# A change to a kernel

A Trainium2 kernel in Tile. Each change is traced through the code before it is run; then its result is given, and at the end why.

## The inputs

From the reference program:

~~~python
D_MODEL = 1024
BATCH = 1
SEQ = 512
DEPTH = 1
HEAD_DIM = 64
HEADS_PER_GROUP = 4
ATTN_PAIRS = ((128, 1), (512, 4), (2048, 16))
N_GROUPS = 3
N_ATTN_HEADS = N_GROUPS * HEADS_PER_GROUP
ATTN_WIDTH = N_ATTN_HEADS * HEAD_DIM
ATTN_OUT_WIDTH = HEADS_PER_GROUP * HEAD_DIM
ATTN_BLOCK = 128
ALIBI_MAX_EXP = 8.0
CONF_WIDTH = 768
CONF_KERNEL = 31
SC_WIDTH = 768
SC_KERNEL = 3
N_BRANCHES = 3
D_FF = 2816
FFN_KERNEL = 3
NORM_EPS = 1e-6
IN_WIDTHS = (ATTN_WIDTH, ATTN_WIDTH, ATTN_WIDTH, CONF_WIDTH, CONF_WIDTH, SC_WIDTH, SC_WIDTH, SC_WIDTH, N_BRANCHES * D_MODEL)
IN_WIDTH = 3 * ATTN_WIDTH + 2 * CONF_WIDTH + 3 * SC_WIDTH + N_BRANCHES * D_MODEL
kernel_name = 'hybrid_dilated_attn_conformer_shortconv_block'
_first_inputs = setup_inputs
_narrow_inputs = setup_inputs
~~~

The reference program's inputs, by name, type and shape:

~~~text
x: float32 [1, 512, 1024]
norm1_g: float32 [1, 1024]
w_in: float32 [1, 1024, 9216]
conf_dw_w: float32 [1, 31, 768]
conf_dw_b: float32 [1, 768]
conf_ln_g: float32 [1, 768]
conf_ln_b: float32 [1, 768]
w_conf_out: float32 [1, 768, 1024]
sc_dw_w: float32 [1, 3, 768]
w_sc_out: float32 [1, 768, 1024]
w_attn_out: float32 [1, 256, 1024]
w_o: float32 [1, 1024, 1024]
norm2_g: float32 [1, 1024]
w_up: float32 [1, 1024, 5632]
ffn_dw_w: float32 [1, 3, 5632]
w_down: float32 [1, 2816, 1024]
final_g: float32 [1024]
~~~

## The kernel

This version passes the check below.

~~~python
from collections import deque
from contextlib import ExitStack
import numpy as np
import concourse.bass as bass
import concourse.tile as tile
from concourse import mybir
from concourse._compat import with_exitstack
F32 = mybir.dt.float32
F32R = mybir.dt.float32r
AF = mybir.ActivationFunctionType
ALU = mybir.AluOpType
AX = mybir.AxisListType
P = 128
D = 1024
S = 512
KD = D // P
HEADS = 4
HD = 64
CONF = 768
KC = CONF // P
CONF_K = 31
DFF = 2816
KF = DFF // P
EPS = 1e-6
NEG = -1e30
N_HEADS_ALL = 12
UNIT = 8
N_UNITS = 1280
WARM = 10
EVERY = 1
GAP = 1
BUSY, FREE = 1.9, 3.0
G1, G2 = 0, 8
CW = 16
CB = CW + KC * CONF_K
LG = CB + KC
LB = LG + KC
SW = LB + KC
FW = SW + KC * 3
NPAR = FW + 2 * KF * 3
BRANCHES = (("w_sc_out", 2, KC), ("w_attn_out", 0, 2), ("w_conf_out", 1, KC))
def weight_units():
    aw = CONF // P
    a0, g0 = 18, 18 + aw
    b0, c0, x0 = 30, 36, 42
    gate0 = 48
    u = []
    for j in range(KC):
        for k in range(KD):
            u += [("w_in", k, a0 + j), ("w_in", k, g0 + j)]
    for g in range(3):
        for m in (0, 6):
            for p in range(2):
                u += [("w_in", k, m + 2 * g + p) for k in range(KD)]
        if g == 0:
            for k in range(KD):
                u += [("w_in", k, 12 + p) for p in range(2)]
    for k in range(KD):
        u += [("w_in", k, 14 + p) for p in range(4)]
    for j in range(KC):
        for m in (c0, x0, b0):
            u += [("w_in", k, m + j) for k in range(KD)]
    for name, br, n in BRANCHES:
        for s in range(KD + 1):
            if s < KD:
                u += [("w_in", k, gate0 + br * KD + s) for k in range(KD)]
            if s >= 1:
                u += [(name, k, s - 1) for k in range(n)]
    for j in range(KD):
        u += [("w_o", k, j) for k in range(KD)]
    for j in range(KF):
        for m in (j, KF + j):
            u += [("w_up", k, m) for k in range(KD)]
    for k in range(KF):
        u += [("w_down", k, c) for c in range(KD)]
    assert len(u) == N_UNITS
    return u
def score_bias():
    slopes = np.exp2(-8.0 * np.arange(1, N_HEADS_ALL + 1, dtype=np.float32) / np.float32(N_HEADS_ALL)).astype(np.float32)
    i = np.arange(P)
    out = np.zeros((4, P, 512), np.float32)
    q, k = i[:, None], np.arange(256)[None, :]
    steps = q + P - k
    ok = (steps >= 0) & (steps <= 128)
    for p in range(2):
        for h in range(2):
            b = np.where(ok, -(slopes[2 * p + h] * steps.astype(np.float32)), np.float32(NEG))
            out[p, :, h * 256 : (h + 1) * 256] = b
    s1 = i[:, None] - i[None, :]
    s2 = s1 // 4
    ok1 = (s1 >= 0) & (s1 <= 128)
    ok2 = (s1 >= 0) & (s2 <= 128) & (s1 % 4 == 0)
    for p in range(2):
        for h in range(2):
            b1 = np.where(ok1, -(slopes[4 + 2 * p + h] * (s1 * 4).astype(np.float32)), np.float32(NEG))
            b2 = np.where(ok2, -(slopes[8 + 2 * p + h] * (s2 * 16).astype(np.float32)), np.float32(NEG))
            out[2 + p, :, h * 256 : h * 256 + 128] = b1
            out[2 + p, :, h * 256 + 128 : (h + 1) * 256] = b2
    return out
def selector():
    s = np.zeros((4, 256), np.float32)
    for h in range(4):
        s[h, (h // 2) * 128 + (h % 2) * 64 : (h // 2) * 128 + (h % 2) * 64 + 64] = 1.0
    return s
@with_exitstack
def trunk(ctx: ExitStack, tc: tile.TileContext, xT, wts, par, bias, sel, ident, fg, out):
    nc = tc.nc
    cp = ctx.enter_context(tc.tile_pool(name="cp", bufs=1))
    wp = ctx.enter_context(tc.tile_pool(name="wp", bufs=3))
    tp = ctx.enter_context(tc.tile_pool(name="tp", bufs=62))
    sp = ctx.enter_context(tc.tile_pool(name="sp", bufs=2))
    pp = ctx.enter_context(tc.tile_pool(name="pp", bufs=8, space=bass.MemoryType.PSUM))
    V, A, T = nc.vector, nc.scalar, nc.tensor
    def t512(dt=F32, name="t", w=512):
        return tp.tile([P, w], dt, tag="t", name=name)
    def ps512(name="ps"):
        return pp.tile([P, 512], F32, tag="ps", name=name)
    chunks = {}
    def prep(c, pieces=1, load=True, work=True):
        n = UNIT * P // pieces
        cut = [slice(i * n, (i + 1) * n) for i in range(pieces)]
        if load:
            w32 = wp.tile([P, UNIT * P], F32, tag="w32", name=f"w32_{c}", bufs=4)
            hi = wp.tile([P, UNIT * P], F32R, tag="whi", name=f"whi_{c}", bufs=WB)
            lo = wp.tile([P, UNIT * P], F32R, tag="wlo", name=f"wlo_{c}", bufs=WB)
            for s in cut:
                nc.sync.dma_start(w32[:, s], wts[c][:, s])
            chunks[c] = (hi, lo)
            w32s[c] = w32
        if work:
            hi, lo = chunks[c]
            for s in cut:
                w_split(c, s)
    w32s = {}
    anchor = [None]
    def w_split(c, s):
        hi, lo = (q[:, s] for q in chunks[c])
        A.copy(hi, w32s[c][:, s])
        anchor[0] = V.tensor_tensor(out=lo, in0=w32s[c][:, s], in1=hi.bitcast(F32), op=ALU.subtract).ins
    WB = 4
    AHEAD = 2
    state = {"unit": 0, "prepped": 0}
    def take(n=1):
        u = state["unit"]
        c, o = divmod(u, UNIT)
        assert o + n <= UNIT
        while state["prepped"] <= min(c + AHEAD, N_UNITS // UNIT - 1):
            prep(state["prepped"])
            state["prepped"] += 1
        state["unit"] += n
        hi, lo = chunks[c]
        return hi[:, o * P : (o + n) * P], lo[:, o * P : (o + n) * P]
    def mm3(ps, w, x, first, last):
        T.matmul(ps, w[0], x[0], start=first, stop=False)
        T.matmul(ps, w[0], x[1], start=False, stop=False)
        T.matmul(ps, w[1], x[0], start=False, stop=last)
    ones32 = cp.tile([P, P], F32, name="ones32")
    V.memset(ones32, 1.0)
    ones = cp.tile([P, P], F32R, name="ones")
    A.copy(ones, ones32)
    zero = t512(F32R, "zero")
    V.memset(zero.bitcast(F32), 0.0)
    warm = ps512("warm")
    for _ in range(WARM):
        T.matmul(warm, zero[:, :P], zero, start=True, stop=True)
    par_sb = cp.tile([P, NPAR], F32, name="par_sb")
    def pc(i):
        return par_sb[:, i : i + 1]
    xts = [t512(name=f"xT{k}") for k in range(KD)]
    def load_x(k, eng=nc.sync):
        eng.dma_start(xts[k], xT[k])
    prep(0, 2, work=False)
    load_x(0, nc.scalar)
    nc.scalar.dma_start(par_sb, par)
    load_x(1)
    load_x(2)
    load_x(3)
    prep(1, 1, work=False)
    for k in range(4, KD):
        load_x(k)
    state["prepped"] = 2
    ident_sb = cp.tile([P, P], F32, name="ident_sb")
    nc.sync.dma_start(ident_sb, ident)
    sel32 = cp.tile([4, 256], F32, name="sel32")
    nc.sync.dma_start(sel32, sel)
    sel_sb = cp.tile([4, 256], F32R, name="sel_sb")
    def split(src, name, hi_scale=None):
        hi = t512(F32R, name + "h")
        lo = t512(F32R, name + "l")
        if hi_scale is None:
            A.copy(hi, src)
            V.tensor_tensor(out=lo, in0=src, in1=hi.bitcast(F32), op=ALU.subtract)
        else:
            A.activation(hi, src, AF.Copy, scale=hi_scale)
            V.scalar_tensor_tensor(out=lo, in0=src, scalar=hi_scale, in1=hi.bitcast(F32), op0=ALU.mult, op1=ALU.subtract)
        return hi, lo
    def tt(out, a, b, op):
        V.tensor_tensor(out=out, in0=a, in1=b, op=op)
    def sumup(parts, name):
        acc = t512(name=name + "acc")
        tt(acc, parts[0], parts[1], ALU.add)
        for q in parts[2:]:
            tt(acc, acc, q, ALU.add)
        return split(acc, name + "s")
    def colsum(hi, lo, name):
        ps = ps512(name + "ps")
        T.matmul(ps, ones, hi, start=True, stop=False)
        T.matmul(ps, ones, lo, start=False, stop=True)
        return ps
    def rsqrt_of(ps, n, name):
        a = t512(name=name + "a")
        V.tensor_scalar(out=a, in0=ps, scalar1=1.0 / n, scalar2=EPS, op0=ALU.mult, op1=ALU.add)
        y = t512(name=name + "y")
        A.activation(y, a, AF.Sqrt)
        r = t512(name=name + "r")
        V.reciprocal(out=r, in_=y)
        A.activation(y, r, AF.Square)
        V.scalar_tensor_tensor(out=y, in0=y, scalar=-0.5, in1=a, op0=ALU.mult, op1=ALU.mult)
        V.scalar_tensor_tensor(out=r, in0=y, scalar=1.5, in1=r, op0=ALU.add, op1=ALU.mult)
        return r
    class Queue:
        def __init__(self):
            self.q = deque()
        def add(self, fn, cost=0.7):
            self.q.append((cost, fn))
        credit = 0.0
        def run(self, budget):
            self.credit += budget
            while self.q and self.credit > 0:
                cost, fn = self.q.popleft()
                with tc.issue_after(anchor[0]):
                    fn()
                self.credit -= cost
        def drain(self):
            self.run(1e9)
    due = {}
    now = [0]
    starts = deque()
    def later(n, fn):
        due.setdefault(now[0] + n, []).append(fn)
    def slot():
        now[0] += 1
        for fn in due.pop(now[0], ()):
            fn()
        if starts and now[0] % EVERY == 0:
            starts.popleft()()
        conv.run(BUSY if due else FREE)
    xg = []
    for k in range(KD):
        w_split(k // 4, slice(k % 4 * 256, (k % 4 + 1) * 256))
        xg.append(split(xts[k], f"xg{k}", pc(G1 + k)))
    A.copy(sel_sb, sel32)
    box = {}
    def squares():
        sq = []
        for k in range(KD):
            q = t512(name=f"sq{k}")
            A.activation(q, xts[k], AF.Square)
            sq.append(q)
        return sumup(sq, "n1")
    def hn_of(k):
        def fn():
            y = t512(name=f"hy{k}")
            V.scalar_tensor_tensor(out=y, in0=xts[k], scalar=pc(G1 + k), in1=box["r1"], op0=ALU.mult, op1=ALU.mult)
            hn[k] = split(y, f"hn{k}")
        return fn
    hn = [None] * KD
    conv = Queue()
    apad = []
    cacc = [None] * KC
    def conf_in(j):
        pa, pg = ps512(f"pa{j}"), ps512(f"pg{j}")
        for k in range(KD):
            wa, wg = take(), take()
            mm3(pa, wa, xg[k], k == 0, k == KD - 1)
            mm3(pg, wg, xg[k], k == 0, k == KD - 1)
        return pa, pg
    def conf_gate(j, pa, pg):
        r1 = box["r1"]
        g = t512(name=f"cg{j}")
        tt(g, pg, r1, ALU.mult)
        A.activation(g, g, AF.Sigmoid)
        a = t512(name=f"ca{j}", w=512 + CONF_K - 1)
        V.memset(a[:, : CONF_K - 1], 0.0)
        av = a[:, CONF_K - 1 :]
        tt(av, pa, r1, ALU.mult)
        tt(av, av, g, ALU.mult)
        apad.append(a)
    def conv_tasks(j):
        def first():
            cacc[j] = t512(name=f"cc{j}")
            V.tensor_scalar(out=cacc[j], in0=apad[j][:, 0:512], scalar1=pc(CW + j * CONF_K), scalar2=pc(CB + j), op0=ALU.mult, op1=ALU.add)
        def tap(t):
            return lambda: V.scalar_tensor_tensor(
                out=cacc[j], in0=apad[j][:, t : t + 512], scalar=pc(CW + j * CONF_K + t), in1=cacc[j], op0=ALU.mult, op1=ALU.add
            )
        return [first] + [tap(t) for t in range(1, CONF_K)]
    conf = [None] * KC
    def ln_tasks():
        def mean_sum():
            parts = sumup(cacc, "lm")
            later(2, lambda: mean(parts))
        def mean(parts):
            ps = colsum(*parts, "lm")
            box["mu"] = t512(name="mu")
            A.activation(box["mu"], ps, AF.Copy, scale=1.0 / CONF)
            for i in range(3):
                later(1 + i, lambda i=i: centre(i))
        def centre(i):
            for j in (2 * i, 2 * i + 1):
                tt(cacc[j], cacc[j], box["mu"], ALU.subtract)
                q = t512(name=f"lq{j}")
                A.activation(q, cacc[j], AF.Square)
                box[f"lq{j}"] = q
            if i == 2:
                later(1, var_sum)
        def var_sum():
            parts = sumup([box[f"lq{j}"] for j in range(KC)], "lv")
            later(2, lambda: var(parts))
        def var(parts):
            box["lr"] = rsqrt_of(colsum(*parts, "lv"), CONF, "lv")
            for i in range(3):
                later(1 + i, lambda i=i: done(i))
        def done(i):
            for j in (2 * i, 2 * i + 1):
                tt(cacc[j], cacc[j], box["lr"], ALU.mult)
                y = t512(name=f"cy{j}")
                A.activation(y, cacc[j], AF.Silu, scale=pc(LG + j), bias=pc(LB + j))
                conf[j] = split(y, f"cf{j}")
        conv.add(mean_sum, 5)
    def perm(ap):
        return ap.rearrange("p (i c) -> p c i", c=4)
    def qk_tile(name, permuted):
        ps = ps512(name)
        for k in range(KD):
            mm3(ps, take(), hn[k], k == 0, k == KD - 1)
        hi, lo = t512(F32R, name + "h"), t512(F32R, name + "l")
        if permuted:
            v4 = lambda t: t.rearrange("p (c i) -> p c i", c=4)
            A.copy(v4(hi), perm(ps))
            tt(v4(lo), perm(ps), v4(hi.bitcast(F32)), ALU.subtract)
        else:
            A.copy(hi, ps)
            tt(lo, ps, hi.bitcast(F32), ALU.subtract)
        return hi, lo
    vt = {}
    U = {}
    stats = {}
    def v_tiles(s, n):
        pss = [ps512(f"pv{s}{t}") for t in range(4)]
        for k in range(KD):
            wh, wl = take(n // P)
            for t in range(4):
                if s == 0:
                    xh, xl = (q[:, t * P : (t + 1) * P] for q in hn[k])
                else:
                    xh, xl = (perm(q)[:, t] for q in hn[k])
                o = pss[t][:, :n]
                T.matmul(o, xh, wh, start=k == 0, stop=False)
                T.matmul(o, xl, wh, start=False, stop=False)
                T.matmul(o, xh, wl, start=False, stop=k == KD - 1)
            if k % (2 if s else 4) == 1 and k < KD - 1:
                slot()
        for t in range(4):
            ps = pss[t]
            hi, lo = t512(F32R, f"v{s}{t}h"), t512(F32R, f"v{s}{t}l")
            A.copy(hi[:, :n], ps[:, :n])
            tt(lo[:, :n], ps[:, :n], hi[:, :n].bitcast(F32), ALU.subtract)
            vt[s, t] = (hi, lo)
        slot()
    def block(s, t, p, qk, nm, l):
        n = 128 if (s == 0 and t == 0) else 256
        sc = t512(name=f"sc{s}{t}{p}")
        scv = sc[:, : 2 * n].rearrange("p (h k) -> p h k", h=2)
        bv = bias_sb[2 * s + p].rearrange("p (h k) -> p h k", h=2)[:, :, 256 - n :]
        for h in range(2):
            ps = ps512(f"psc{s}{t}{p}{h}")
            rows = slice(h * HD, (h + 1) * HD)
            qs = slice(t * P, (t + 1) * P)
            ks = slice(max(t - 1, 0) * P, (t + 1) * P) if s == 0 else qs
            for i, (q, k) in enumerate(qk):
                o = ps[:, :n] if s == 0 else ps[:, i * P : (i + 1) * P]
                qh, ql = q[p][0][rows, qs], q[p][1][rows, qs]
                kh, kl = k[p][0][rows, ks], k[p][1][rows, ks]
                T.matmul(o, qh, kh, start=True, stop=False)
                T.matmul(o, qh, kl, start=False, stop=False)
                T.matmul(o, ql, kh, start=False, stop=True)
            V.scalar_tensor_tensor(out=scv[:, h], in0=ps[:, :n], scalar=HD**-0.5, in1=bv[:, h], op0=ALU.mult, op1=ALU.add)
        c0 = t * 4 + p * 2
        V.tensor_reduce(out=nm[:, c0 : c0 + 2], in_=scv, op=ALU.max, axis=AX.X, negate=True)
        for h in range(2):
            A.activation(scv[:, h], scv[:, h], AF.Exp, bias=nm[:, c0 + h : c0 + h + 1], accum_out=l[:, c0 + h : c0 + h + 1])
        later(GAP, lambda: block_t(s, t, p, n, sc, scv))
    def block_t(s, t, p, n, sc, scv):
        pt = ps512(f"pt{s}{t}{p}")
        nb = n // P
        for h in range(2):
            for b in range(nb):
                T.transpose(pt[:, (b * 2 + h) * P : (b * 2 + h + 1) * P], scv[:, h, b * P : (b + 1) * P], ident_sb)
        w = nb * 256
        hi, lo = t512(F32R, f"pth{s}{t}{p}"), t512(F32R, f"ptl{s}{t}{p}")
        A.copy(hi[:, :w], pt[:, :w])
        tt(lo[:, :w], pt[:, :w], hi[:, :w].bitcast(F32), ALU.subtract)
        later(1, lambda: block_v(s, t, p, nb, hi, lo))
    def block_v(s, t, p, nb, hi, lo):
        po = ps512(f"po{s}{t}{p}")
        for b in range(nb):
            if s == 0:
                vv, co = vt[0, max(t - 1, 0) + b], p * P
            else:
                vv, co = vt[1, t], b * 256 + p * P
            vh, vl = (q[:, co : co + P] for q in vv)
            bs = slice(b * 256, (b + 1) * 256)
            T.matmul(po[:, :256], vh, hi[:, bs], start=b == 0, stop=False)
            T.matmul(po[:, :256], vh, lo[:, bs], start=False, stop=False)
            T.matmul(po[:, :256], vl, hi[:, bs], start=False, stop=b == nb - 1)
        for h in range(2):
            rows = slice(h * HD, (h + 1) * HD)
            if s == 0:
                A.copy(U[s, p][rows, t * P : (t + 1) * P], po[rows, h * P : (h + 1) * P])
            else:
                A.copy(perm(U[s, p][rows])[:, t], po[rows, h * P : (h + 1) * P])
        if (s, t, p) == (1, 3, 1):
            later(1, combine_rows)
    def attn_tasks(s, qk):
        nm = sp.tile([P, 16], F32, tag=f"nm{s}", name=f"nm{s}")
        l = sp.tile([P, 16], F32, tag=f"l{s}", name=f"l{s}")
        stats[s] = (nm, l)
        for p in range(2):
            U[s, p] = t512(name=f"U{s}{p}")
        for t in range(4):
            for p in range(2):
                starts.append(lambda t=t, p=p: block(s, t, p, qk, nm, l))
    oT = [None, None]
    def combine_rows():
        rows = {}
        for i, nm in enumerate(("m", "l")):
            for s in range(2):
                ps = ps512(f"st{nm}{s}")
                for t in range(4):
                    T.transpose(ps[0:4, t * P : (t + 1) * P], stats[s][i][:, t * 4 : (t + 1) * 4], ident_sb)
                r = t512(name=f"row{nm}{s}")[0:4]
                if s == 0:
                    A.copy(r, ps[0:4])
                else:
                    A.copy(perm(r), ps[0:4].rearrange("p (c i) -> p c i", c=4))
                rows[nm, s] = r
        mn = t512(name="mn")[0:4]
        tt(mn, rows["m", 0], rows["m", 1], ALU.min)
        e = {}
        den = t512(name="den")[0:4]
        for s in range(2):
            d = rows["m", s]
            tt(d, mn, d, ALU.subtract)
            A.activation(d, d, AF.Exp)
            e[s] = d
            tt(rows["l", s], rows["l", s], d, ALU.mult)
        tt(den, rows["l", 0], rows["l", 1], ALU.add)
        V.reciprocal(out=den, in_=den)
        f = {}
        for s in range(2):
            tt(e[s], e[s], den, ALU.mult)
            hi, lo = t512(F32R, f"fh{s}")[0:4], t512(F32R, f"fl{s}")[0:4]
            A.copy(hi, e[s])
            tt(lo, e[s], hi.bitcast(F32), ALU.subtract)
            f[s] = (hi, lo)
        for p in range(2):
            later(3 + p, lambda p=p: combine_out(f, p))
    def combine_out(f, p):
        if True:
            for s in range(2):
                ps = ps512(f"F{s}{p}")
                T.matmul(ps, sel_sb[:, p * P : (p + 1) * P], f[s][0], start=True, stop=False)
                T.matmul(ps, sel_sb[:, p * P : (p + 1) * P], f[s][1], start=False, stop=True)
                tt(U[s, p], ps, U[s, p], ALU.mult)
            tt(U[0, p], U[0, p], U[1, p], ALU.add)
            oT[p] = split(U[0, p], f"oT{p}")
    short = [None] * KC
    def sc_in(j):
        pt = []
        for n in "cxb":
            ps = ps512(f"p{n}{j}")
            for k in range(KD):
                mm3(ps, take(), hn[k], k == 0, k == KD - 1)
            slot()
            pt.append(ps)
            if n == "c":
                c = t512(name=f"sc_c{j}")
                A.copy(c, ps)
            elif n == "x":
                tt(c, ps, c, ALU.mult)
                y = t512(name=f"sc_y{j}")
                A.activation(y, c, AF.Copy, scale=pc(SW + 3 * j + 2))
                for t in (1, 0):
                    d = 2 - t
                    V.scalar_tensor_tensor(
                        out=y[:, d:], in0=c[:, : 512 - d], scalar=pc(SW + 3 * j + t), in1=y[:, d:], op0=ALU.mult, op1=ALU.add
                    )
            else:
                tt(y, ps, y, ALU.mult)
                short[j] = split(y, f"sh{j}")
    got = {}
    for j in range(KC):
        got[j] = conf_in(j)
        if j == 0:
            parts = squares()
            continue
        if j == 1:
            box["r1"] = rsqrt_of(colsum(*parts, "n1"), D, "n1")
        for i in (0, 1) if j == 1 else (j,):
            conf_gate(i, *got[i])
        if j < 5:
            for k in (2 * j - 2, 2 * j - 1):
                hn_of(k)()
        if j % 2 == 1:
            for a, b in zip(conv_tasks(j - 1), conv_tasks(j)):
                conv.add(a)
                conv.add(b)
        conv.run(2.1)
    ln_tasks()
    bias_sb = []
    for i in range(4):
        t = t512(name=f"bias{i}")
        nc.sync.dma_start(t, bias[i])
        bias_sb.append(t)
    def qk_pair(g):
        out = []
        for m in "qk":
            o = []
            for p in range(2):
                o.append(qk_tile(f"{m}{g}{p}", g > 0))
                slot()
            out.append(o)
        return out
    qk0 = qk_pair(0)
    v_tiles(0, 256)
    attn_tasks(0, [qk0])
    qk12 = [qk_pair(1), qk_pair(2)]
    v_tiles(1, 512)
    attn_tasks(1, qk12)
    for j in range(KC):
        sc_in(j)
    mixed = [None] * KD
    def gate(j, br):
        ps = ps512(f"gt{j}{br}")
        for k in range(KD):
            mm3(ps, take(), hn[k], k == 0, k == KD - 1)
        g = t512(name=f"sg{j}{br}")
        A.activation(g, ps, AF.Sigmoid)
        return g
    def merge(j, br, g):
        ps = ps512(f"mo{j}{br}")
        x = {0: oT, 1: conf, 2: short}[br]
        for k in range(len(x)):
            mm3(ps, take(), x[k], k == 0, k == len(x) - 1)
        tt(g, ps, g, ALU.mult)
        if mixed[j] is None:
            mixed[j] = g
        else:
            tt(mixed[j], mixed[j], g, ALU.add)
        if br == BRANCHES[-1][1]:
            mixed[j] = split(mixed[j], f"mx{j}")
    for _, br, n in BRANCHES:
        if br == 0:
            assert oT[1] is not None
        if br == 1:
            assert conf[-1] is not None
        for s in range(KD + 1):
            if s < KD:
                g = gate(s, br)
                slot()
            if s >= 1:
                merge(s - 1, br, before)
                if n > 2:
                    slot()
            before = g
    assert not due
    xr = []
    for k in range(KD):
        t = t512(name=f"xr{k}")
        nc.sync.dma_start(t, xT[k])
        xr.append(t)
    xg2 = []
    sq2 = []
    x1 = []
    for j in range(KD):
        ps = ps512(f"wo{j}")
        for k in range(KD):
            mm3(ps, take(), mixed[k], k == 0, k == KD - 1)
        tt(xr[j], ps, xr[j], ALU.add)
        x1.append(xr[j])
        xg2.append(split(xr[j], f"xh{j}", pc(G2 + j)))
        q = t512(name=f"s2{j}")
        A.activation(q, xr[j], AF.Square)
        sq2.append(q)
        if j == 1:
            acc2 = t512(name="acc2")
            tt(acc2, sq2[0], sq2[1], ALU.add)
        elif j > 1:
            tt(acc2, acc2, q, ALU.add)
    h2 = [None] * KD
    x1t = [[None, None] for _ in range(4)]
    n2s = split(acc2, "n2s")
    def norm2():
        hi, lo = n2s
        ps = ps512("n2ps")
        T.matmul(ps, ones, hi, start=True, stop=False)
        T.matmul(ps, ones, lo, start=False, stop=True)
        box["r2"] = rsqrt_of(ps, D, "n2")
    def h2_of(k):
        y = t512(name=f"h2y{k}")
        V.scalar_tensor_tensor(out=y, in0=x1[k], scalar=pc(G2 + k), in1=box["r2"], op0=ALU.mult, op1=ALU.mult)
        h2[k] = split(y, f"h2{k}")
    def x1_rows(t, hf):
        ps = ps512(f"xt{t}{hf}")
        for i in range(4):
            T.transpose(ps[:, i * P : (i + 1) * P], x1[hf * 4 + i][:, t * P : (t + 1) * P], ident_sb)
        o = t512(name=f"x1t{t}{hf}")
        A.copy(o, ps)
        x1t[t][hf] = o
    RAW = 3
    ff = [None] * KF
    def up_mm(j, m, x):
        ps = ps512(f"up{m}{j}")
        for k in range(KD):
            mm3(ps, take(), x[k], k == 0, k == KD - 1)
        return ps
    def up_conv(j, m, ps, raw):
        w = FW + 3 * (m * KF + j)
        c = t512(name=f"uc{m}{j}")
        if raw:
            u = t512(name=f"uu{m}{j}")
            tt(u, ps, box["r2"], ALU.mult)
            ps = u
        A.activation(c, ps, AF.Copy, scale=pc(w + 2))
        for t in (1, 0):
            d = 2 - t
            V.scalar_tensor_tensor(out=c[:, d:], in0=ps[:, : 512 - d], scalar=pc(w + t), in1=c[:, d:], op0=ALU.mult, op1=ALU.add)
        return c
    KEEP = 3
    def f_split(k, hf):
        hi = t512(F32R, f"fh{k}{hf}")
        s = slice(hf * 256, (hf + 1) * 256)
        A.copy(hi[:, :256], ff[k][:, s])
        lo = hi[:, 256:]
        tt(lo, ff[k][:, s], hi[:, :256].bitcast(F32), ALU.subtract)
        return hi[:, :256], lo
    order = list(range(KF - 1, KF - 1 - KEEP, -1)) + list(range(KF - KEEP))
    use = [(k, 0) for k in range(KF)] + [(k, 1) for k in order]
    parts = {}
    def f_parts(n):
        for i in range(len(parts), min(n + 3, len(use))):
            parts[i] = f_split(*use[i])
        return parts[n]
    for j in range(KF):
        raw = j < RAW
        pss = []
        for m in range(2):
            pss.append(up_mm(j, m, xg2 if raw else h2))
            if j == m == 0:
                norm2()
        cs = [up_conv(j, m, pss[m], raw) for m in range(2)]
        A.activation(cs[0], cs[0], AF.Silu)
        f = t512(name=f"ff{j}")
        tt(f, cs[0], cs[1], ALU.mult)
        ff[j] = f
        if j == KF - 2:
            f_parts(0)
        if j < RAW:
            for k in range(j * KD // RAW, (j + 1) * KD // RAW):
                h2_of(k)
        elif j < RAW + 8:
            x1_rows((j - RAW) // 2, (j - RAW) % 2)
    fg_sb = [t512(name=f"fg{h}") for h in range(2)]
    for h in range(2):
        nc.sync.dma_start(fg_sb[h], fg[:, h * 512 : (h + 1) * 512].broadcast_to([P, 512]))
    base = state["unit"] // UNIT
    state["unit"] = None
    def wd(k):
        c = base + k
        while state["prepped"] <= min(c + AHEAD, N_UNITS // UNIT - 1):
            prep(state["prepped"])
            state["prepped"] += 1
        return chunks[c]
    def down(ps, f, w, t, first, last, pieces, which):
        fh, fl = (q[:, t * P : (t + 1) * P] for q in f)
        for i in which:
            h, a, n = pieces[i]
            wh, wl = (q[:, h * 512 + a : h * 512 + a + n] for q in w)
            o = ps[i][:, :n]
            T.matmul(o, fh, wh, start=first, stop=False)
            T.matmul(o, fl, wh, start=False, stop=False)
            T.matmul(o, fh, wl, start=False, stop=last)
    def rows_of(t, sums):
        a = sp.tile([P, 1], F32, tag="fa", name=f"fa{t}")
        r = sp.tile([P, 1], F32, tag="fr", name=f"fr{t}")
        z = sp.tile([P, 1], F32, tag="fz", name=f"fz{t}")
        tt(a, sums[0], sums[1], ALU.add)
        for q in sums[2:]:
            tt(a, a, q, ALU.add)
        V.tensor_scalar(out=a, in0=a, scalar1=1.0 / D, scalar2=EPS, op0=ALU.mult, op1=ALU.add)
        A.activation(z, a, AF.Sqrt)
        V.reciprocal(out=r, in_=z)
        tt(z, r, r, ALU.mult)
        V.scalar_tensor_tensor(out=z, in0=z, scalar=-0.5, in1=a, op0=ALU.mult, op1=ALU.mult)
        V.scalar_tensor_tensor(out=r, in0=z, scalar=1.5, in1=r, op0=ALU.add, op1=ALU.mult)
        return r
    HALVES = ((0, 0, 512), (1, 0, 512))
    THIRDS = ((0, 0, 512), (1, 0, 256), (1, 256, 256))
    def residual(t, n, ps, piece):
        h, a, w = piece
        q = x1t[t][h][:, a : a + w]
        tt(q, ps[n][:, :w], q, ALU.add)
        ss = sp.tile([P, 1], F32, tag=f"ss{n}", name=f"ss{t}{n}")
        junk = t512(name=f"jk{t}{n}")
        A.activation(junk[:, :w], q, AF.Square, accum_out=ss)
        return ss
    def finish(t, sums, pieces):
        h = pieces[0][0]
        tt(x1t[t][h], x1t[t][h], fg_sb[h], ALU.mult)
        r = rows_of(t, sums)
        for n, (h, a, w) in enumerate(pieces):
            q, g = x1t[t][h][:, a : a + w], fg_sb[h][:, a : a + w]
            if n == 0:
                A.activation(q, q, AF.Copy, scale=r)
            else:
                V.scalar_tensor_tensor(out=q, in0=q, scalar=r, in1=g, op0=ALU.mult, op1=ALU.mult)
            c = h * 512 + a
            nc.sync.dma_start(out[t * P : (t + 1) * P, c : c + w], q)
    acc = [[ps512(f"dn{t}{h}") for h in range(2)] for t in range(2)]
    for k in range(KF):
        f, w = f_parts(k), wd(k)
        for t in range(2):
            down(acc[t], f, w, t, k == 0, k == KF - 1, HALVES, range(2))
    for t in range(2):
        finish(t, [residual(t, n, acc[t], x) for n, x in enumerate(HALVES)], HALVES)
    acc = [[ps512(f"dn{2 + t}{h}") for h in range(2 + t)] for t in range(2)]
    def again(i):
        if i < KF and i not in done:
            done.add(i)
            prep(base + order[i])
    done = set(range(KEEP))
    tail = []
    for i, k in enumerate(order):
        for n in range(i, i + AHEAD + 1):
            again(n)
        f, w = f_parts(KF + i), chunks[base + k]
        if i < KF - KEEP:
            for t in range(2):
                pieces = THIRDS if t else HALVES
                down(acc[t], f, w, t, i == 0, False, pieces, range(len(pieces)))
        else:
            tail.append((f, w))
    for t in range(2):
        sums = []
        pieces = THIRDS if t else HALVES
        for n, x in enumerate(pieces):
            for i, (f, w) in enumerate(tail):
                down(acc[t], f, w, t, False, i == KEEP - 1, pieces, (n,))
            sums.append(residual(2 + t, n, acc[t], x))
        finish(2 + t, sums, pieces)
def pack_weights(a):
    mats = {n: a[n][0] for n in ("w_in", "w_conf_out", "w_sc_out", "w_attn_out", "w_o", "w_up", "w_down")}
    units = weight_units()
    out = np.empty((N_UNITS // UNIT, P, UNIT, P), np.float32)
    for i, (m, k, c) in enumerate(units):
        out[i // UNIT, :, i % UNIT, :] = mats[m][k * P : (k + 1) * P, c * P : (c + 1) * P]
    return out.reshape(N_UNITS // UNIT, P, UNIT * P)
def pack_params(a):
    def rows(v):
        return np.asarray(v).reshape(-1, P).T
    def taps(w):
        k, c = w.shape
        return np.transpose(w.reshape(k, c // P, P), (2, 1, 0)).reshape(P, -1)
    cols = [
        rows(a["norm1_g"][0]),
        rows(a["norm2_g"][0]),
        taps(a["conf_dw_w"][0]),
        rows(a["conf_dw_b"][0]),
        rows(a["conf_ln_g"][0]),
        rows(a["conf_ln_b"][0]),
        taps(a["sc_dw_w"][0]),
        taps(a["ffn_dw_w"][0]),
    ]
    return np.ascontiguousarray(np.concatenate(cols, axis=1))
def kernel(**inputs):
    import concourse.bacc as bacc
    from concourse.bass_utils import run_bass_kernel_spmd
    a = {k: np.asarray(v) for k, v in inputs.items()}
    arrays = {
        "xT": np.ascontiguousarray(a["x"][0].T).reshape(KD, P, S),
        "wts": pack_weights(a),
        "par": pack_params(a),
        "bias": score_bias(),
        "sel": selector(),
        "ident": np.eye(P, dtype=np.float32),
        "fg": np.ascontiguousarray(a["final_g"]).reshape(1, D),
    }
    nc = bacc.Bacc("TRN2", target_bir_lowering=False, num_devices=1)
    args = [nc.dram_tensor(n, v.shape, F32, kind="ExternalInput").ap() for n, v in arrays.items()]
    out = nc.dram_tensor("out", (S, D), F32, kind="ExternalOutput").ap()
    with tile.TileContext(nc) as tc:
        trunk(tc, *args, out)
    r = run_bass_kernel_spmd(nc, [arrays], core_ids=[0])
    return r.results[0]["out"].reshape(1, S, D)
~~~

## The check

Each version is built for the chip and then run in the instruction-level simulator with its race detector on. The run must end, and the outputs must be finite and agree with the reference within bounds. A version can fail by a data race, a semaphore race, a deadlock, NaN or inf, wrong values, a read of memory that it has not written, or a refusal by the build. The simulator fills memory that was never written with NaN and refuses most reads of bytes that still belong to an earlier tile. Tile gives a tile its slot at its first write; tiles of one tag take their slots in the order in which the code first writes them, while other ready work may be reordered; a deadlock over slots is found when the kernel is built.

## Change 1, to the kernel above

~~~diff
--- before.py
+++ after.py
@@ -28,8 +28,11 @@
 N_UNITS = 1280
 WARM = 10
 EVERY = 1
-GAP = 1
-BUSY, FREE = 1.9, 3.0
+RAW = 3
+KEEP = 3
+CONV = 1.4
+GAP = 2
+BUSY, FREE = 2.2, 3.0
 G1, G2 = 0, 8
 CW = 16
 CB = CW + KC * CONF_K
@@ -107,8 +110,9 @@
     nc = tc.nc
     cp = ctx.enter_context(tc.tile_pool(name="cp", bufs=1))
     wp = ctx.enter_context(tc.tile_pool(name="wp", bufs=3))
-    tp = ctx.enter_context(tc.tile_pool(name="tp", bufs=62))
+    tp = ctx.enter_context(tc.tile_pool(name="tp", bufs=52))
     sp = ctx.enter_context(tc.tile_pool(name="sp", bufs=2))
+    kp = ctx.enter_context(tc.tile_pool(name="kp", bufs=8))
     pp = ctx.enter_context(tc.tile_pool(name="pp", bufs=8, space=bass.MemoryType.PSUM))
     V, A, T = nc.vector, nc.scalar, nc.tensor
     def t512(dt=F32, name="t", w=512):
@@ -116,21 +120,20 @@
     def ps512(name="ps"):
         return pp.tile([P, 512], F32, tag="ps", name=name)
     chunks = {}
-    def prep(c, pieces=1, load=True, work=True):
-        n = UNIT * P // pieces
-        cut = [slice(i * n, (i + 1) * n) for i in range(pieces)]
-        if load:
-            w32 = wp.tile([P, UNIT * P], F32, tag="w32", name=f"w32_{c}", bufs=4)
+    def prep(c, load=((0, UNIT * P),), work=True):
+        if c not in chunks:
+            w32s[c] = wp.tile([P, UNIT * P], F32, tag="w32", name=f"w32_{c}", bufs=4)
             hi = wp.tile([P, UNIT * P], F32R, tag="whi", name=f"whi_{c}", bufs=WB)
             lo = wp.tile([P, UNIT * P], F32R, tag="wlo", name=f"wlo_{c}", bufs=WB)
-            for s in cut:
-                nc.sync.dma_start(w32[:, s], wts[c][:, s])
             chunks[c] = (hi, lo)
-            w32s[c] = w32
+        for a, b in load:
+            nc.sync.dma_start(w32s[c][:, a:b], wts[c][:, a:b])
         if work:
-            hi, lo = chunks[c]
-            for s in cut:
-                w_split(c, s)
+            with ExitStack() as order:
+                if c == 2:
+                    for q in last:
+                        order.enter_context(tc.issue_after(q))
+                w_split(c, slice(0, UNIT * P))
     w32s = {}
     anchor = [None]
     def w_split(c, s):
@@ -167,32 +170,31 @@
     def pc(i):
         return par_sb[:, i : i + 1]
     xts = [t512(name=f"xT{k}") for k in range(KD)]
-    def load_x(k, eng=nc.sync):
-        eng.dma_start(xts[k], xT[k])
-    prep(0, 2, work=False)
-    load_x(0, nc.scalar)
-    nc.scalar.dma_start(par_sb, par)
-    load_x(1)
-    load_x(2)
-    load_x(3)
-    prep(1, 1, work=False)
-    for k in range(4, KD):
-        load_x(k)
+    prep(0, work=False, load=((0, 256),))
+    nc.sync.dma_start(xts[0], xT[0])
+    nc.sync.dma_start(par_sb[:, :CW], par[:, :CW])
+    prep(0, work=False, load=((256, 1024),))
+    for k in range(1, 4):
+        nc.sync.dma_start(xts[k], xT[k])
+    for h in range(2):
+        prep(1, work=False, load=((h * 512, h * 512 + 512),))
+        for k in range(4 + 2 * h, 6 + 2 * h):
+            nc.sync.dma_start(xts[k], xT[k])
+    nc.sync.dma_start(par_sb[:, CW:], par[:, CW:])
     state["prepped"] = 2
     ident_sb = cp.tile([P, P], F32, name="ident_sb")
-    nc.sync.dma_start(ident_sb, ident)
     sel32 = cp.tile([4, 256], F32, name="sel32")
-    nc.sync.dma_start(sel32, sel)
     sel_sb = cp.tile([4, 256], F32R, name="sel_sb")
-    def split(src, name, hi_scale=None):
-        hi = t512(F32R, name + "h")
-        lo = t512(F32R, name + "l")
+    last = []
+    def split(src, name, hi_scale=None, into=None):
+        hi, lo = into or (t512(F32R, name + "h"), t512(F32R, name + "l"))
         if hi_scale is None:
             A.copy(hi, src)
             V.tensor_tensor(out=lo, in0=src, in1=hi.bitcast(F32), op=ALU.subtract)
         else:
-            A.activation(hi, src, AF.Copy, scale=hi_scale)
-            V.scalar_tensor_tensor(out=lo, in0=src, scalar=hi_scale, in1=hi.bitcast(F32), op0=ALU.mult, op1=ALU.subtract)
+            a = A.activation(hi, src, AF.Copy, scale=hi_scale)
+            b = V.scalar_tensor_tensor(out=lo, in0=src, scalar=hi_scale, in1=hi.bitcast(F32), op0=ALU.mult, op1=ALU.subtract)
+            last[:] = [a.ins, b.ins]
         return hi, lo
     def tt(out, a, b, op):
         V.tensor_tensor(out=out, in0=a, in1=b, op=op)
@@ -247,9 +249,11 @@
         conv.run(BUSY if due else FREE)
     xg = []
     for k in range(KD):
-        w_split(k // 4, slice(k % 4 * 256, (k % 4 + 1) * 256))
-        xg.append(split(xts[k], f"xg{k}", pc(G1 + k)))
-    A.copy(sel_sb, sel32)
+        with ExitStack() as order:
+            for q in last:
+                order.enter_context(tc.issue_after(q))
+            w_split(k // 4, slice(k % 4 * 256, (k % 4 + 1) * 256))
+            xg.append(split(xts[k], f"xg{k}", pc(G1 + k)))
     box = {}
     def squares():
         sq = []
@@ -343,6 +347,20 @@
             A.copy(hi, ps)
             tt(lo, ps, hi.bitcast(F32), ALU.subtract)
         return hi, lo
+    def k_blocks(name):
+        hi, lo = (kp.tile([P, 1024], F32R, tag="kb", name=name + n) for n in "hl")
+        v = lambda q, h: q[h * HD : (h + 1) * HD].rearrange("p (t h i) -> p t h i", t=4, h=2)
+        for q in (hi, lo):
+            for h in range(2):
+                nc.gpsimd.memset(v(q.bitcast(F32), h)[:, :, 1 - h], 0.0)
+        ps = ps512(name)
+        for k in range(KD):
+            mm3(ps, take(), hn[k], k == 0, k == KD - 1)
+        for h in range(2):
+            src = perm(ps[h * HD : (h + 1) * HD])
+            A.copy(v(hi, h)[:, :, h], src)
+            tt(v(lo, h)[:, :, h], src, v(hi.bitcast(F32), h)[:, :, h], ALU.subtract)
+        return hi, lo
     vt = {}
     U = {}
     stats = {}
@@ -373,19 +391,25 @@
         sc = t512(name=f"sc{s}{t}{p}")
         scv = sc[:, : 2 * n].rearrange("p (h k) -> p h k", h=2)
         bv = bias_sb[2 * s + p].rearrange("p (h k) -> p h k", h=2)[:, :, 256 - n :]
-        for h in range(2):
-            ps = ps512(f"psc{s}{t}{p}{h}")
-            rows = slice(h * HD, (h + 1) * HD)
-            qs = slice(t * P, (t + 1) * P)
-            ks = slice(max(t - 1, 0) * P, (t + 1) * P) if s == 0 else qs
-            for i, (q, k) in enumerate(qk):
-                o = ps[:, :n] if s == 0 else ps[:, i * P : (i + 1) * P]
-                qh, ql = q[p][0][rows, qs], q[p][1][rows, qs]
-                kh, kl = k[p][0][rows, ks], k[p][1][rows, ks]
-                T.matmul(o, qh, kh, start=True, stop=False)
-                T.matmul(o, qh, kl, start=False, stop=False)
-                T.matmul(o, ql, kh, start=False, stop=True)
-            V.scalar_tensor_tensor(out=scv[:, h], in0=ps[:, :n], scalar=HD**-0.5, in1=bv[:, h], op0=ALU.mult, op1=ALU.add)
+        qs = slice(t * P, (t + 1) * P)
+        def scores(o, x, y):
+            T.matmul(o, x[0], y[0], start=True, stop=False)
+            T.matmul(o, x[0], y[1], start=False, stop=False)
+            T.matmul(o, x[1], y[0], start=False, stop=True)
+        if s == 0:
+            q, k = qk[0]
+            ks = slice(max(t - 1, 0) * P, (t + 1) * P)
+            for h in range(2):
+                ps = ps512(f"psc{s}{t}{p}{h}")
+                rows = slice(h * HD, (h + 1) * HD)
+                scores(ps[:, :n], [x[rows, qs] for x in q[p]], [x[rows, ks] for x in k[p]])
+                V.scalar_tensor_tensor(out=scv[:, h], in0=ps[:, :n], scalar=HD**-0.5, in1=bv[:, h], op0=ALU.mult, op1=ALU.add)
+        else:
+            ps = ps512(f"psc{s}{t}{p}")
+            for g, (q, k) in enumerate(qk):
+                o = ps.rearrange("p (h g i) -> p g h i", h=2, g=2)[:, g]
+                scores(o, [x[:, qs] for x in q[p]], [x[:, t * 256 : (t + 1) * 256] for x in k[p]])
+            V.scalar_tensor_tensor(out=sc, in0=ps, scalar=HD**-0.5, in1=bias_sb[2 * s + p], op0=ALU.mult, op1=ALU.add)
         c0 = t * 4 + p * 2
         V.tensor_reduce(out=nm[:, c0 : c0 + 2], in_=scv, op=ALU.max, axis=AX.X, negate=True)
         for h in range(2):
@@ -516,8 +540,11 @@
             for a, b in zip(conv_tasks(j - 1), conv_tasks(j)):
                 conv.add(a)
                 conv.add(b)
-        conv.run(2.1)
+        conv.run(CONV)
     ln_tasks()
+    nc.sync.dma_start(ident_sb, ident)
+    nc.sync.dma_start(sel32, sel)
+    A.copy(sel_sb, sel32)
     bias_sb = []
     for i in range(4):
         t = t512(name=f"bias{i}")
@@ -528,7 +555,7 @@
         for m in "qk":
             o = []
             for p in range(2):
-                o.append(qk_tile(f"{m}{g}{p}", g > 0))
+                o.append(k_blocks(f"kb{g}{p}") if m == "k" and g else qk_tile(f"{m}{g}{p}", g > 0))
                 slot()
             out.append(o)
         return out
@@ -618,7 +645,6 @@
         o = t512(name=f"x1t{t}{hf}")
         A.copy(o, ps)
         x1t[t][hf] = o
-    RAW = 3
     ff = [None] * KF
     def up_mm(j, m, x):
         ps = ps512(f"up{m}{j}")
@@ -637,21 +663,13 @@
             d = 2 - t
             V.scalar_tensor_tensor(out=c[:, d:], in0=ps[:, : 512 - d], scalar=pc(w + t), in1=c[:, d:], op0=ALU.mult, op1=ALU.add)
         return c
-    KEEP = 3
-    def f_split(k, hf):
-        hi = t512(F32R, f"fh{k}{hf}")
-        s = slice(hf * 256, (hf + 1) * 256)
-        A.copy(hi[:, :256], ff[k][:, s])
-        lo = hi[:, 256:]
-        tt(lo, ff[k][:, s], hi[:, :256].bitcast(F32), ALU.subtract)
-        return hi[:, :256], lo
-    order = list(range(KF - 1, KF - 1 - KEEP, -1)) + list(range(KF - KEEP))
-    use = [(k, 0) for k in range(KF)] + [(k, 1) for k in order]
+    def f_split(k):
+        if k < 8:
+            both = kp.tile([P, 1024], F32R, tag="kb", name=f"fb{k}")
+            parts[k] = split(ff[k], None, into=(both[:, :512], both[:, 512:]))
+        else:
+            parts[k] = split(ff[k], f"fh{k}")
     parts = {}
-    def f_parts(n):
-        for i in range(len(parts), min(n + 3, len(use))):
-            parts[i] = f_split(*use[i])
-        return parts[n]
     for j in range(KF):
         raw = j < RAW
         pss = []
@@ -659,45 +677,44 @@
             pss.append(up_mm(j, m, xg2 if raw else h2))
             if j == m == 0:
                 norm2()
+                for k in range(KD):
+                    h2_of(k)
         cs = [up_conv(j, m, pss[m], raw) for m in range(2)]
         A.activation(cs[0], cs[0], AF.Silu)
         f = t512(name=f"ff{j}")
         tt(f, cs[0], cs[1], ALU.mult)
         ff[j] = f
         if j == KF - 2:
-            f_parts(0)
-        if j < RAW:
-            for k in range(j * KD // RAW, (j + 1) * KD // RAW):
-                h2_of(k)
-        elif j < RAW + 8:
+            for k in range(3):
+                f_split(k)
+        if RAW <= j < RAW + 8:
             x1_rows((j - RAW) // 2, (j - RAW) % 2)
     fg_sb = [t512(name=f"fg{h}") for h in range(2)]
     for h in range(2):
         nc.sync.dma_start(fg_sb[h], fg[:, h * 512 : (h + 1) * 512].broadcast_to([P, 512]))
     base = state["unit"] // UNIT
-    state["unit"] = None
     def wd(k):
         c = base + k
         while state["prepped"] <= min(c + AHEAD, N_UNITS // UNIT - 1):
             prep(state["prepped"])
             state["prepped"] += 1
         return chunks[c]
-    def down(ps, f, w, t, first, last, pieces, which):
-        fh, fl = (q[:, t * P : (t + 1) * P] for q in f)
-        for i in which:
-            h, a, n = pieces[i]
-            wh, wl = (q[:, h * 512 + a : h * 512 + a + n] for q in w)
-            o = ps[i][:, :n]
-            T.matmul(o, fh, wh, start=first, stop=False)
+    acc = {}
+    def down(k, t, halves=(0, 1)):
+        fh, fl = (q[:, t * P : (t + 1) * P] for q in parts[k])
+        for h in halves:
+            if k == 0:
+                acc[t, h] = ps512(f"dn{t}{h}")
+            o = acc[t, h]
+            wh, wl = (q[:, h * 512 : (h + 1) * 512] for q in wd(k))
+            T.matmul(o, fh, wh, start=k == 0, stop=False)
             T.matmul(o, fl, wh, start=False, stop=False)
-            T.matmul(o, fh, wl, start=False, stop=last)
+            T.matmul(o, fh, wl, start=False, stop=k == KF - 1)
     def rows_of(t, sums):
         a = sp.tile([P, 1], F32, tag="fa", name=f"fa{t}")
         r = sp.tile([P, 1], F32, tag="fr", name=f"fr{t}")
         z = sp.tile([P, 1], F32, tag="fz", name=f"fz{t}")
         tt(a, sums[0], sums[1], ALU.add)
-        for q in sums[2:]:
-            tt(a, a, q, ALU.add)
         V.tensor_scalar(out=a, in0=a, scalar1=1.0 / D, scalar2=EPS, op0=ALU.mult, op1=ALU.add)
         A.activation(z, a, AF.Sqrt)
         V.reciprocal(out=r, in_=z)
@@ -705,60 +722,37 @@
         V.scalar_tensor_tensor(out=z, in0=z, scalar=-0.5, in1=a, op0=ALU.mult, op1=ALU.mult)
         V.scalar_tensor_tensor(out=r, in0=z, scalar=1.5, in1=r, op0=ALU.add, op1=ALU.mult)
         return r
-    HALVES = ((0, 0, 512), (1, 0, 512))
-    THIRDS = ((0, 0, 512), (1, 0, 256), (1, 256, 256))
-    def residual(t, n, ps, piece):
-        h, a, w = piece
-        q = x1t[t][h][:, a : a + w]
-        tt(q, ps[n][:, :w], q, ALU.add)
-        ss = sp.tile([P, 1], F32, tag=f"ss{n}", name=f"ss{t}{n}")
-        junk = t512(name=f"jk{t}{n}")
-        A.activation(junk[:, :w], q, AF.Square, accum_out=ss)
+    def residual(t, h):
+        q = x1t[t][h]
+        tt(q, acc[t, h], q, ALU.add)
+        ss = sp.tile([P, 1], F32, tag=f"ss{h}", name=f"ss{t}{h}")
+        junk = t512(name=f"jk{t}{h}")
+        A.activation(junk, q, AF.Square, accum_out=ss)
         return ss
-    def finish(t, sums, pieces):
-        h = pieces[0][0]
-        tt(x1t[t][h], x1t[t][h], fg_sb[h], ALU.mult)
+    def finish(t, sums):
+        y = x1t[t]
+        nc.gpsimd.tensor_tensor(out=y[0], in0=y[0], in1=fg_sb[0], op=ALU.mult)
         r = rows_of(t, sums)
-        for n, (h, a, w) in enumerate(pieces):
-            q, g = x1t[t][h][:, a : a + w], fg_sb[h][:, a : a + w]
-            if n == 0:
-                A.activation(q, q, AF.Copy, scale=r)
-            else:
-                V.scalar_tensor_tensor(out=q, in0=q, scalar=r, in1=g, op0=ALU.mult, op1=ALU.mult)
-            c = h * 512 + a
-            nc.sync.dma_start(out[t * P : (t + 1) * P, c : c + w], q)
-    acc = [[ps512(f"dn{t}{h}") for h in range(2)] for t in range(2)]
-    for k in range(KF):
-        f, w = f_parts(k), wd(k)
-        for t in range(2):
-            down(acc[t], f, w, t, k == 0, k == KF - 1, HALVES, range(2))
-    for t in range(2):
-        finish(t, [residual(t, n, acc[t], x) for n, x in enumerate(HALVES)], HALVES)
-    acc = [[ps512(f"dn{2 + t}{h}") for h in range(2 + t)] for t in range(2)]
-    def again(i):
-        if i < KF and i not in done:
-            done.add(i)
-            prep(base + order[i])
-    done = set(range(KEEP))
-    tail = []
-    for i, k in enumerate(order):
-        for n in range(i, i + AHEAD + 1):
-            again(n)
-        f, w = f_parts(KF + i), chunks[base + k]
-        if i < KF - KEEP:
-            for t in range(2):
-                pieces = THIRDS if t else HALVES
-                down(acc[t], f, w, t, i == 0, False, pieces, range(len(pieces)))
-        else:
-            tail.append((f, w))
-    for t in range(2):
+        V.scalar_tensor_tensor(out=y[1], in0=y[1], scalar=r, in1=fg_sb[1], op0=ALU.mult, op1=ALU.mult)
+        A.activation(y[0], y[0], AF.Copy, scale=r)
+        for h in range(2):
+            nc.sync.dma_start(out[t * P : (t + 1) * P, h * 512 : (h + 1) * 512], y[h])
+    for k in range(3, KF):
+        f_split(k)
+    for t in ((0, 1), (2, 3)):
+        for k in range(2):
+            for i in t:
+                down(k, i)
+    for k in range(2, KF - KEEP):
+        for t in range(4):
+            down(k, t)
+    for t in range(4):
         sums = []
-        pieces = THIRDS if t else HALVES
-        for n, x in enumerate(pieces):
-            for i, (f, w) in enumerate(tail):
-                down(acc[t], f, w, t, False, i == KEEP - 1, pieces, (n,))
-            sums.append(residual(2 + t, n, acc[t], x))
-        finish(2 + t, sums, pieces)
+        for h in range(2):
+            for k in range(KF - KEEP, KF):
+                down(k, t, (h,))
+            sums.append(residual(t, h))
+        finish(t, sums)
 def pack_weights(a):
     mats = {n: a[n][0] for n in ("w_in", "w_conf_out", "w_sc_out", "w_attn_out", "w_o", "w_up", "w_down")}
     units = weight_units()
~~~

### Trace

**Step 1, the hunks in order.**
- Constants: `RAW`, `KEEP` and `CONV = 1.4` become globals, `GAP` goes 1→2, `BUSY` 1.9→2.2.
- Pools: `tp` goes 62→52 slots; new `kp` has 8 slots under tag `kb`.
- `prep`: partial loads through `load`; chunk 2's split is ordered behind `last`.
- Start: loads are reordered, `par` goes in two pieces, and `ident`/`sel` loads move after `ln_tasks()`.
- `split` gains `into` and records `last`; the `xg` loop chains with `issue_after`.
- `k_blocks`: zero-padded k tiles in `kp` for groups 1 and 2.
- `block`: for s=1, both heads go into one bank through a strided output.
- `h2_of` all runs at j=0; `f_split` makes full-width pairs, k<8 in `kp`.
- Down projection: one pass with eight accumulators; `finish` uses GpSimd for one product.

**Step 2, start.** Is any piece of chunk 0, chunk 1, x or `par` lost? Chunk 0 loads 0:256 and 256:1024, chunk 1 loads 0:512 and 512:1024. x loads 0, then 1–3, then 4,5 and 6,7. `par` loads :16 and 16:. The second `prep(0, ...)` finds `c not in chunks` false, so no tile is replaced. `prep` reads `last` only with `work` true, first by `take` after the xg loop, so it exists. Each `issue_after` names an earlier instruction, so there is no cycle. `sel_sb`, `ident_sb` are written before the blocks. Nothing lost.

**Step 3, `k_blocks` and the s=1 scores.** The view is (t, h, i). Rows of head h get data at column block h and zeros at `1 - h`, so all 1024 columns of both halves are written. With q at 128 partitions, columns t·256..+256 give head 0's 128 scores, then head 1's. The output `"p (h g i) -> p g h i"` puts group g at h·256+g·128, matching bias rows. `start=True` for g=1 clears the bank's bits, as the Trainium skill's PSUM page states, but g=0's group is finished by then and data is kept. GpSimd touches only SBUF here. Values agree.

**Step 4, SBUF space.** `tp`: 52 × 2176 = 113152. `kp`: 8 × 4096 = 32768. `wp`: 12 × 4096 = 49152. `cp` and `sp` add about 6 KB. The sum is near 201000 of about 212800, so about 12 KB spare.

**Step 5, tag `t` in attention 0.** Ten slots went and only the eight k tiles moved out, while `GAP = 2` keeps each `sc` longer. Does 52 hold? Live after `v_tiles(0, 256)`:
- `hn`: 16, read until the gates.
- conv: six `apad` and `cacc[0]`, `cacc[1]`, 8.
- `bias_sb`: 4. `qk0`: 2·2·2 = 8. `vt[0, t]`: 8.

Total 44. `xts` and `xg` are dead by then. Conv credit is 5·1.4 + 7·3.0 = 28, 40 tasks, so the first pair (62 tasks) is still running.

**Step 6, run the slots.** In a slot, due work goes first, then one block start, then conv. Block b starts at slot b+1, its `block_t` runs at slot b+3, its `block_v` at b+4; within a slot `block_t` was registered earlier and comes first.
- q10: 46. Slot 1, sc0: 47. q11: 49. Slot 2, sc1: 50.
- Slot 3: `block_t` of 0 frees sc0: 49, then takes pth/ptl: 51; sc2: 52.
- Slot 4: sc1 freed by its transposes, pth of 1 takes it. ptl of 1 needs a slot; block 0's value matmuls need no new `t` tile and free its two. Then 51, U00 makes 52. sc3 must wait for sc2's transposes, which need only PSUM and free it.
- q20: block 1's value matmuls free two, q20 takes both: 52.

So code order already overflows and survives only on later work that is ready.

**Step 7, follow with every generous release.** Slot 5: pth/ptl of 2 need two slots. sc3's transposes (slot 6) release one. Conv may run ahead: credit at slot 7 is 28 + 7·2.2 = 43.4 = 62 tasks, so `apad[0]` and `apad[1]` can be released, two more. ptl of 2 then fits, and U01 after it. Block 2's value matmuls free its pair; sc4 and half of q21 go in, and sc4's transposes (slot 7) free the slot for the other half.

Now the next first write is pth of block 3, `A.copy(hi[:, :w], pt[:, :w])` at slot 6. Live:
- `hn` 16
- `apad[2..5]` 4 and `cacc[0]`, `cacc[1]` 2
- `bias_sb` 4
- `qk0` 8
- `vt[0, *]` 8
- U00, U01 2
- q10, q11, q20, q21 8

That is 16+6+4+8+8+2+8 = 52. No slot is left for pth3.

**Step 8, can anything free one?** `vt[0, 0]` is still read by `block_v` of block 3 (t=1, p=1, `max(t - 1, 0) + b`), which needs pth3 itself. `qk0` is read by blocks 6 and 7. Their score banks come after `po` of block 3 in tag `ps`, whose first write is the matmul waiting for pth3, so those cannot be first written either. `bias_sb[0]` and `[1]` are read into sc6 and sc7, later tiles of tag `t`; `[2]`, `[3]` wait for attention 1. q1x and q2x wait for attention 1. `cacc[2]`'s first write is conv task 63, behind pth3 in tag `t`, so `apad[2..5]` stay. `hn` is still needed by `v_tiles(1, 512)`, `sc_in` and the gates. `cacc[0]`, `cacc[1]` wait for the layer norm; U waits for `combine_out`. No holder can leave.

**Step 9, does the same count contradict the earlier kernel?** There 62 slots with `GAP = 1` had `block_v` registered before `block_t`. Just before slot 7's end it holds 61; k21 asks for 63, and `block_v` of block 5 needs no new `t` tile, frees pt and `vt[0, 1]`, and closes it. So the count fits that version, with nearly no margin.

**Step 10, the remaining places.** Down: chunks base..base+3 occupy four `whi` slots, and base+4 is prepared at k=2, after both pairs used base. The last three chunks, base+19..21, stay live through the tail. Eight `dn` banks equal `pp`. `f_split` fills `kb` only after the k blocks are dead; in `tp` the end holds 28 + 10 tiles. `finish` reads GpSimd's product only in SBUF. No fault there.

**Step 11, weighing.** Scores, loads, space and the down pass close. The slot cycle of steps 7 and 8 holds even with every possible early release: pth3 needs a slot that only work behind pth3 can free. The forecast is a deadlock over `tp` slots found at build.

Verdict before the run: it deadlocks (chance of passing: 10 in 100).

### Result

The version deadlocked.

~~~text
DeadlockException: Deadlock detected!
Tile pth011_1345 (needed by I-1347, InstTensorCopy from kernel.py::426) is waiting for a slot of tag 't' of pool 'tp' (bufs=52); all of that tag's slots are held by U00_996, U01_997, bias0_687, bias1_689, bias2_691, bias3_693, ca2_429, ca3_512, ca4_595, ca5_678, cc0_360, cc1_362, hn0h_350, hn0l_351, hn1h_356, hn1l_357, hn2h_435, hn2l_436, hn3h_441, hn3l_442, hn4h_518, hn4l_519, hn5h_524, hn5l_525, hn6h_601, hn6l_602, hn7h_607, hn7l_608, k00h_805, k00l_806, k01h_844, k01l_845, q00h_726, q00l_727, q01h_766, q01l_767, q10h_1029, q10l_1030, q11h_1081, q11l_1082, q20h_1269, q20l_1270, q21h_1336, q2 [cut]
Tile whi_29_1586 (needed by I-1589, InstTensorCopy from kernel.py::141) is waiting for a slot of tag 'whi' of pool 'wp' (bufs=4); all of that tag's slots are held by whi_25_1307, whi_26_1383, whi_27_1461, whi_28_1535.
Tile w32_33_1783 (needed by I-1786, InstDMACopy from kernel.py::130) is waiting for a slot of tag 'w32' of pool 'wp' (bufs=4); all of that tag's slots are held by w32_29_1585, w32_30_1636, w32_31_1679, w32_32_1735.
If the tiles on a line above must be live at the same time, raise bufs= for their tag or give some of them another tag.
  line 796, in kernel: with tile.TileContext(nc) as tc:
~~~

## Trying a fix

Steps 7 and 8 found this fault: `pth011_1345` is pth of block 3 and finds all 52 slots of tag `t` held. The printed holders match step 7 until the cut at `q2`, including `bias2_691` and `bias3_693`, idle until attention 1. Code order needs 59; late loads save two, leaving 57.

~~~diff
--- before.py
+++ after.py
@@ -111,5 +111,5 @@
     cp = ctx.enter_context(tc.tile_pool(name="cp", bufs=1))
     wp = ctx.enter_context(tc.tile_pool(name="wp", bufs=3))
-    tp = ctx.enter_context(tc.tile_pool(name="tp", bufs=52))
+    tp = ctx.enter_context(tc.tile_pool(name="tp", bufs=57))
     sp = ctx.enter_context(tc.tile_pool(name="sp", bufs=2))
     kp = ctx.enter_context(tc.tile_pool(name="kp", bufs=8))
@@ -547,8 +547,10 @@
     A.copy(sel_sb, sel32)
     bias_sb = []
-    for i in range(4):
-        t = t512(name=f"bias{i}")
-        nc.sync.dma_start(t, bias[i])
-        bias_sb.append(t)
+    def load_bias(s):
+        for i in (2 * s, 2 * s + 1):
+            t = t512(name=f"bias{i}")
+            nc.sync.dma_start(t, bias[i])
+            bias_sb.append(t)
+    load_bias(0)
     def qk_pair(g):
         out = []
@@ -565,4 +567,5 @@
     qk12 = [qk_pair(1), qk_pair(2)]
     v_tiles(1, 512)
+    load_bias(1)
     attn_tasks(1, qk12)
     for j in range(KC):
~~~

In code order attention 0 now peaks at 57, at `block_t` of blocks 3 and 4; attention 1 stays near 53 and the layer norm near 51, so no slot cycle should remain. Five more slots take 10880 bytes, for about 211900 of about 212800: roughly 1 KB spare, the tightest point. `bias2` and `bias3` arrive before their first block. A fault hidden behind the deadlock, in the new scores or the down pass, stays possible but unlikely. Chance of passing: 80 in 100.

The patched version passed the check.

The run confirms that 57 slots with the late `load_bias(1)` remove the slot cycle and that space still fits; the patched version was not run on a chip. The patch cures the fault. It gives back five of the ten slots that the change removed, and the head start of the loads of `bias2` and `bias3`. Neither hunk is proven necessary.

## Why change 1 failed

The rule comes from the check's text: tiles of one tag are first written in code order, so when every holder can be released only by work behind the waiting write, none ever leaves. The earlier kernel was protected by 62 slots, against a code-order peak of 61, and by `GAP = 1`, which freed `vt[0, 0]` sooner: block 3's value matmuls came a slot earlier.

On a chip. The build stops while the instructions are being ordered, so no program exists and nothing reaches a chip.

The trace in hindsight. The forecast of the trace is right, but the count in step 9 is not. Steps 7 and 8 decided the case, and `ca0` and `ca1` are already released, as step 7 assumed. Step 9 counts too high: block 6, started in slot 7, is the last reader of the q00 and k00 tiles and of `bias_sb[0]`, so 56 are held at that slot's end and k21 asks for 58. The peak there is 61, after q21, which fits 62 without block 5's `block_v`, so the step's conclusion of a narrow fit stands. The patched version settles that 57 slots with the two late bias loads suffice, and that steps 2, 3, 4 and 10 hid no second fault that the check sees.

To carry over. When a change shrinks a shared tag's `bufs` or delays the consumers that release its tiles, list the live tiles at each first write in code order and ask whether any holder can leave without work queued behind that write.
